# A change to a kernel

A Trainium2 kernel in Tile for eight cores. Each change is traced through the code before it is run; then its result is given, and at the end why.

## The inputs

From the reference program:

~~~python
D_MODEL = 2048
BATCH = 1
SEQ = 256
DEPTH = 2
CHUNK = 64
LEFT_CHUNKS = 8
BAND = (LEFT_CHUNKS + 1) * CHUNK
HEAD_DIM = 128
N_HEADS_TOTAL = D_MODEL // HEAD_DIM
N_HEADS_MEM = 4
N_HEADS_MAIN = N_HEADS_TOTAL - N_HEADS_MEM
W_MAIN = N_HEADS_MAIN * HEAD_DIM
W_MEM = N_HEADS_MEM * HEAD_DIM
N_MEM = 256
D_FF = 4 * D_MODEL
REL_CLIP = 256
Q_BLOCK = 128
N_A = DEPTH // 2
N_B = DEPTH - N_A
EPS = 1e-6
kernel_name = "yoco_chunked_relpos_stickbreaking_memory_block"
_drawn_inputs = setup_float32
def setup_float32(seed: int = 0) -> dict:
    key = jax.random.key(0)
    ks = jax.random.split(key, 16)
    f32 = jnp.float32
    nrm = lambda k, shape, s: jax.random.normal(k, shape, f32) * s
    gain = lambda k, shape: 1.0 + 0.05 * jax.random.normal(k, shape, f32)
    return {
        "x": nrm(ks[0], (BATCH, SEQ, D_MODEL), 1.0),
        "mem": nrm(ks[1], (BATCH, N_MEM, D_MODEL), 1.0),
        "norm_attn": gain(ks[2], (DEPTH, D_MODEL)),
        "norm_mem": gain(ks[3], (DEPTH, D_MODEL)),
        "norm_mlp": gain(ks[4], (DEPTH, D_MODEL)),
        "w_in_a": nrm(ks[5], (N_A, D_MODEL, 3 * W_MAIN + W_MEM), D_MODEL ** -0.5),
        "qk_gain_a": gain(ks[6], (N_A, 2, HEAD_DIM)),
        "rel_bias": nrm(ks[7], (N_A, 2 * REL_CLIP + 1, N_HEADS_MAIN), 0.1),
        "norm_kv": gain(ks[8], (D_MODEL,)),
        "w_kv_shared": nrm(ks[9], (D_MODEL, 2 * W_MAIN), D_MODEL ** -0.5),
        "w_q_b": nrm(ks[10], (N_B, D_MODEL, W_MAIN + W_MEM), D_MODEL ** -0.5),
        "w_mem_kv": nrm(ks[11], (DEPTH, D_MODEL, 2 * W_MEM), D_MODEL ** -0.5),
        "qk_gain_mem": gain(ks[12], (DEPTH, 2, HEAD_DIM)),
        "w_o": nrm(ks[13], (DEPTH, D_MODEL, D_MODEL), D_MODEL ** -0.5),
        "w_mlp_in": nrm(ks[14], (DEPTH, D_MODEL, D_FF), D_MODEL ** -0.5),
        "w_mlp_out": nrm(ks[15], (DEPTH, D_FF, D_MODEL), D_FF ** -0.5),
    }
def setup_float32(seed=0):
    import zlib
    import numpy as np
    out = dict(_drawn_inputs(seed))
    spreads = {}
    factors = {'norm_attn': 3.75,
     'norm_mem': 8.0,
     'qk_gain_a': 5.636,
     'rel_bias': 4.152,
     'norm_kv': 2.882,
     'qk_gain_mem': 8.0}
    for name, (base, spread) in spreads.items():
        noise = np.random.default_rng([zlib.crc32(name.encode()), seed]).standard_normal(out[name].shape)
        drawn = base * np.exp(spread * noise) if base else spread * noise
        out[name] = __import__('jax').numpy.asarray(drawn.astype(out[name].dtype))
    for name, factor in factors.items():
        out[name] = (out[name] * factor).astype(out[name].dtype)
    return out
def setup_inputs():
    return {k: jnp.asarray(v).astype(jnp.bfloat16) for k, v in setup_float32(0).items()}
~~~

## The kernel

This version passes the check below. Parts that the changes do not touch are left out, as marked.

~~~python
import math
import numpy as np
from concourse import mybir
import concourse.bass as bass
ALL = ("core_a", "core_b", "hbm")
RG = [list(range(8))]
NEG = -1.0e30
def input_shard_spec():
    return {
        "norm_mlp": (None, ALL),
        "norm_kv": (ALL,),
        "w_q_b": (None, None, ALL),
        "w_o": (None, None, ALL),
        "w_mlp_in": (None, None, ALL),
        "w_mlp_out": (None, ALL, None),
    }
def kernel(tc, ins, outs):
    nc = tc.nc
    bf = mybir.dt.bfloat16
    f16 = mybir.dt.float16
    f32 = mybir.dt.float32
    A = mybir.ActivationFunctionType
    O = mybir.AluOpType
    X = mybir.AxisListType.X
    V, S, PE, G = nc.vector, nc.scalar, nc.tensor, nc.gpsimd
    out = outs[0][0]
    tab = np.zeros((8, 128, 4), np.float32)
    for c in range(8):
        f = 1.0 if c >= 6 else 0.0
        tab[c, :, 0] = f
        tab[c, :, 1] = 1.0 - f
        tab[c, :, 2] = -(1.0 - f)
        tab[c, :, 3] = -f
    roles = nc.inline_tensor(tab, "roles")
# ... lines 35 to 42 stand in the diff
        tc.psum_pool(name="at", bufs=4) as at,
# ... lines 44 to 129 stand in the diff
        idb = cp.tile([128, 128], bf, name="idb")
        V.tensor_copy(idb[:], idf[:])
        idh = cp.tile([128, 128], f16, name="idh")
        V.tensor_copy(idh[:], idf[:])
        ones = cp.tile([128, 128], f32, name="ones")
        V.memset(ones[:], 1.0)
        cst = cp.tile([128, 4], f32, name="cst")
        V.memset(cst[:, 0:1], 1e-6)
        V.memset(cst[:, 1:2], -0.5 * math.log(128.0))
        V.memset(cst[:, 2:3], -math.log(128.0))
        EPS, LNS, LN128 = cst[:, 0:1], cst[:, 1:2], cst[:, 2:3]
        pg = at.tile([128, 56], bf, name="pg", tag="at")
        PE.transpose(pg[:], gst[:], idb[0:56, 0:56])
        gain = cp.tile([128, 56], f32, name="gain")
        V.tensor_copy(gain[:], pg[:])
        def feat_major(src, g0, name, act=()):
            dst = a4(f16, [128, 16, 128], name)
            for j in range(2):
                ps = pj.tile([128, 8, 128], bf, name="pst", tag="pj")
                for i in range(8):
                    k = j * 8 + i
                    PE.transpose(ps[:, i, :], src[:, k * 128:(k + 1) * 128], idb[:])
                if j in act:
                    for i in range(8):
                        k = j * 8 + i
                        S.activation(dst[:, k, :], ps[:, i, :], A.Copy, scale=gain[:, g0 + k:g0 + k + 1])
                else:
                    V.tensor_tensor(dst[:, j * 8:j * 8 + 8, :], ps[:], gain[:, g0 + j * 8:g0 + j * 8 + 8].unsqueeze(2).to_broadcast([128, 8, 128]), O.mult)
            return dst
        def norm_stats(src_ss, scale, name):
            L = sp.tile([128, 1], f32, name="stL")
            S.activation(L[:], src_ss, A.Ln, scale=scale, bias=EPS)
            r = cp.tile([128, 4], f32, name=name)
            S.activation(r[:, 0:1], L[:], A.Exp, scale=-0.5)
            S.activation(r[:, 1:2], L[:], A.Exp, scale=-1.0, bias=LN128)
            V.tensor_scalar(r[:, 2:3], L[:], -0.5, None, O.mult)
            V.tensor_scalar(r[:, 3:4], r[:, 2:3], LNS, None, O.add)
            return r
        def row_stats(src, name):
            ss = sp.tile([128, 1], f32, name="ss")
            junk = a4(bf, [128, 2048], "junk")
            S.activation(junk[:], src, A.Square, accum_out=ss[:])
            return norm_stats(ss[:], 1.0 / 2048, name)
        def head_ss(ps):
            ss = sp.tile([128, 2], f32, name="hss")
            junk = sp.tile([128, 128], bf, name="junkh")
            for s in range(2):
                S.activation(junk[:], ps[:, s * 128:(s + 1) * 128], A.Square, accum_out=ss[:, s:s + 1])
            return ss
        def head_scale(ss, r2s, lnr):
            L = sp.tile([128, 2], f32, name="hL")
            S.activation(L[:], ss[:], A.Ln, scale=r2s, bias=EPS)
            e = sp.tile([128, 2], f32, name="hE")
            S.activation(e[:], L[:], A.Exp, scale=-0.5, bias=lnr)
            return e
        def scaled_heads(ps, sc, g, name):
            n = sp.tile([128, 256], f32, name=name)
            for s in range(2):
                V.scalar_tensor_tensor(n[:, s * 128:(s + 1) * 128], ps[:, s * 128:(s + 1) * 128], sc[:, s:s + 1], g[:], O.mult, O.mult)
            return n
        def heads_T(n):
            ps = at.tile([128, 2, 128], f32, name="psT", tag="at")
# ... lines 192 to 201 stand in the diff
        G.memset(m0[0:64, 0, 64:128], NEG)
        G.memset(m0[:, 0, 128:256], NEG)
        G.memset(m0[0:64, 1, 192:256], NEG)
        m0f = a4(f32, [128, 2, 256], "m0f")
        V.tensor_scalar(m0f[:], m0[:], F1, None, O.mult)
        bias0 = []
        for b in range(2):
            t = cp.tile([128, 2, 256], bf, name=f"bias0_{b}")
            n = 128 * (b + 1)
            for s in range(2):
                V.scalar_tensor_tensor(t[:, s, 0:n], H[:, s, 0:n][:, ::-1], F1, m0f[:, b, 0:n], O.mult, O.add)
                if b == 0:
                    V.tensor_copy(t[:, s, 128:256], m0f[:, 0, 128:256])
            bias0.append(t)
        m1 = a4(f32, [128, 2, 256], "m1")
        G.memset(m1[:], 0.0)
        for b in range(2):
            G.affine_select(out=m1[:, b, :], in_=m1[:, b, :], compare_op=O.is_gt, fill=NEG, base=128 * b, pattern=[[-1, 256]], channel_multiplier=1)
        mask1 = cp.tile([128, 2, 256], bf, name="mask1")
        V.tensor_scalar(mask1[:], m1[:], F1, None, O.mult)
        def gather(t, n, dt, name, b):
            g = a4(dt, [128, 8, n], name)
            with tc.collective(replica_groups=RG, shared_outs=[g[:]], sems=1, stream=b) as cc:
                (rs,) = cc.sems
                inc = cc.remote_dma_broadcast_einops(g[:], t[:], remote_sem=rs, repeat="R p f -> S p R f")
                cc.wait_inc(rs, inc, acquire=[g[:]])
            return g
        kT = cp.tile([128, 2, 256], f32, name="kT0")
        v0 = cp.tile([128, 2, 256], f16, name="v0")
        kTp = cp.tile([128, 2, 256], f32, name="kTp")
        vp = cp.tile([128, 2, 256], f16, name="vp")
        k1 = cp.tile([128, 2, 256], f32, name="kT1")
# ... lines 234 to 249 stand in the diff
            return kn
# ... lines 251 to 257 stand in the diff
            pT = heads_T(qn)
            qT = sp.tile([128, 2, 128], f32, name="qT")
            S.copy(qT[:], pT[:])
            return qT
        def softmax0(b, qT):
            sc = at.tile([128, 2, 256], f32, name="sc", tag="at")
            for s in range(2):
                PE.matmul(sc[:, s, :], lhsT=idb[:], rhs=bias0[b][:, s, :], start=True, stop=False)
                PE.matmul(sc[:, s, :], lhsT=qT[:, s, :], rhs=kT[:, s, :], start=False, stop=True)
            nm = sp.tile([128, 2], f32, name="nm")
            V.reduce_max(nm[:], sc[:], axis=X, negate=True)
            ex = sp.tile([128, 2, 256], f32, name="ex")
            l = sp.tile([128, 2], f32, name="l")
            for s in range(2):
                S.activation(ex[:, s, :], sc[:, s, :], A.Exp, bias=nm[:, s:s + 1], accum_out=l[:, s:s + 1])
            rl = sp.tile([128, 2], f32, name="rl")
            V.reciprocal(rl[:], l[:])
            P = sp.tile([128, 2, 256], f16, name="P")
            for s in range(2):
                V.tensor_scalar(P[:, s, :], ex[:, s, :], rl[:, s:s + 1], None, O.mult)
            return P
        def probs_T(P):
            ps = at.tile([128, 2, 2, 128], f16, name="psP", tag="at")
            for s in range(2):
                for kb in range(2):
                    PE.transpose(ps[:, s, kb, :], P[:, s, kb * 128:(kb + 1) * 128], idh[:])
            PT = sp.tile([128, 2, 2, 128], f16, name="PT")
            V.tensor_copy(PT[:], ps[:])
            return PT
        def values(l, b, PT):
            py = at.tile([128, 2, 128], f32, name="psY", tag="at")
            for s in range(2):
                for kb in range(2):
                    vt = v0 if l == 0 else (vp if (b == 0 and kb == 1) else v1)
                    PE.matmul(py[:, s, :], lhsT=vt[:, kb, s * 128:(s + 1) * 128], rhs=PT[:, s, kb, :], start=kb == 0, stop=kb == 1)
            y = sp.tile([128, 256], f16, name="y")
            S.copy(y[:], py[:])
            return gather(y, 256, f16, f"yg{l}{b}", b)
        def out_proj(l, b, yg):
            ps = pj.tile([128, 2, 128], f32, name="pswo", tag="pj")
            for j in range(2):
                for k in range(16):
                    PE.matmul(ps[:, j, :], lhsT=wo[l][:, k, j * 128:(j + 1) * 128], rhs=yg[:, k // 2, (k % 2) * 128:(k % 2) * 128 + 128], start=k == 0, stop=k == 15)
            V.tensor_tensor(hT[b][:], hT[b][:], ps[:], O.add)
        def send_h(b, cols, name):
            hg = sp.tile([128, len(cols) * 256], f16, name=f"hg{len(cols)}")
            gs = [a4(f16, [128, 8, 256], f"{name}_{i}") for i in range(len(cols))]
            with tc.collective(replica_groups=RG, shared_outs=[g[:] for g in gs], sems=len(cols), stream=b) as cc:
                for i, c in enumerate(cols):
                    for j in range(2):
                        V.tensor_scalar(hg[:, i * 256 + j * 128:i * 256 + (j + 1) * 128], hT[b][:, j, :], gain[:, c + j:c + j + 1], None, O.mult)
                    inc = cc.remote_dma_broadcast_einops(gs[i][:], hg[:, i * 256:(i + 1) * 256], remote_sem=cc.sems[i], repeat="R p f -> S p R f")
                    cc.wait_inc(cc.sems[i], inc, acquire=[gs[i][:]])
            sq = sp.tile([128, 2, 128], f32, name="sq")
            S.activation(sq[:], hT[b][:], A.Square)
            return gs, sq
        def send_ss(b, sq):
            ps = at.tile([128, 1], f32, name="pss", tag="at")
            for j in range(2):
                PE.matmul(ps[:], lhsT=sq[:, j, :], rhs=ones[:, 0:1], start=j == 0, stop=j == 1)
            st = sp.tile([128, 1], f32, name="sst")
            V.tensor_copy(st[:], ps[:])
            sg = sp.tile([128, 8, 1], f32, name="sg")
            with tc.collective(replica_groups=RG, shared_outs=[sg[:]], sems=1, stream=2 + b) as cc:
                inc = cc.remote_dma_broadcast_einops(sg[:], st[:], remote_sem=cc.sems[0], repeat="R p f -> S p R f")
                cc.wait_inc(cc.sems[0], inc, acquire=[sg[:]])
            ss = sp.tile([128, 1], f32, name="ssr")
            V.reduce_sum(ss[:], sg[:, :, 0], axis=X)
            return ss
        def inv_ms(ss):
            t = sp.tile([128, 1], f32, name="ims")
            V.tensor_scalar(t[:], ss[:], 1.0 / 2048, 1e-6, O.mult, O.add)
# ... lines 330 to 332 left out
        def mlp_in(l, hg, g, q):
            ps = pj.tile([128, 4, 128], f32, name="psin", tag="pj")
            for i in range(4):
                n = q * 4 + i
                w = win[l][n // 2]
                for k in range(16):
                    PE.matmul(ps[:, i, :], lhsT=w[:, k, (n % 2) * 128:(n % 2) * 128 + 128], rhs=hg[:, k // 2, (k % 2) * 128:(k % 2) * 128 + 128], start=k == 0, stop=k == 15)
            r = sp.tile([128, 4, 128], f32, name="relu")
            S.activation(r[:], ps[:], A.Relu)
            V.scalar_tensor_tensor(g[:, q * 4:q * 4 + 4, :], ps[:], 0.0, r[:], O.max, O.mult)
        def mlp_out(l, g, part, q):
            ps = pj.tile([128, 512], f32, name="psou", tag="pj")
            w = wout[l][q]
            if l == 0:
                for i in range(4):
                    for k in range(8):
                        PE.matmul(ps[:, i * 128:(i + 1) * 128], lhsT=w[:, k, i * 128:(i + 1) * 128], rhs=g[:, k, :], start=k == 0, stop=k == 7)
            else:
                for k in range(8):
                    PE.matmul(ps[:], lhsT=g[:, k, :], rhs=w[:, k, :], start=k == 0, stop=k == 7)
            o, p = part[:, 2 * q:2 * q + 2, :], ps[:].rearrange("p (a f) -> p a f", a=2)
            if q % 2 == 0:
                S.copy(o, p)
            else:
                V.tensor_copy(o, p)
        def new_g():
            return sp.tile([128, 8, 128], bf, name="g")
        def new_part():
            return a4(bf, [128, 8, 256], "part")
        def exchange(t, b):
            rc = a4(bf, [128, 8, 256], "rc")
            with tc.collective(replica_groups=RG, shared_outs=[rc[:]], sems=1, stream=b) as cc:
                (rs,) = cc.sems
                inc = cc.remote_dma_broadcast_einops(rc[:], t[:], remote_sem=rs, rearrange="R p S f -> S p R f")
                cc.wait_inc(rs, inc, acquire=[rc[:]])
            return rc
        def partial_sum(rc):
            ps = pj.tile([128, 256], f32, name="psrs", tag="pj")
            for r in range(8):
                PE.matmul(ps[:], lhsT=idb[:], rhs=rc[:, r, :], start=r == 0, stop=r == 7)
            return ps
        def inv_ms_rows(ss):
            r2 = inv_ms(ss)
            dg = sp.tile([128, 128], f32, name="dg")
            V.tensor_scalar(dg[:], idf[:], r2[:], None, O.mult)
            pb = at.tile([128, 128], f32, name="psR", tag="at")
            PE.matmul(pb[:], lhsT=ones[:], rhs=dg[:], start=True, stop=True)
            R2 = sp.tile([128, 128], f32, name="R2")
            V.tensor_copy(R2[:], pb[:])
            return R2
        def add_mlp0(b, rc, R2):
            ps = partial_sum(rc)
            t = sp.tile([128, 2, 128], f32, name="mo")
            V.tensor_tensor(t[:], ps[:].rearrange("p (j t) -> p j t", j=2), R2[:].unsqueeze(1).to_broadcast([128, 2, 128]), O.mult)
            V.tensor_tensor(hT[b][:], hT[b][:], t[:], O.add)
        def kview(g):
# ... lines 389 to 395 stand in the diff
            V.tensor_scalar(rf[:], hr[:, 0:1], F1, None, O.mult)
            V.scalar_tensor_tensor(v1[:, b, :], ps[:, 256:512], rf[:], vp[:, b, :], O.mult, O.add)
            return hr, rf, kn
        def kv1_fin(b, kn):
            pT = heads_T(kn)
# ... lines 401 to 407 stand in the diff
            e2 = sp.tile([128, 2], f32, name="e2")
            V.tensor_scalar(e2[:], e[:], F, rs[:], O.mult, O.add)
            return scaled_heads(ps, e2, gq[1], "qn")
        def stick1(b, qT):
            z = at.tile([128, 2, 256], f32, name="z", tag="at")
            for s in range(2):
                PE.matmul(z[:, s, :], lhsT=idb[:], rhs=mask1[:, b, :], start=True, stop=False)
                if b == 0:
                    PE.matmul(z[:, s, 0:128], lhsT=qT[:, s, :], rhs=k1[:, s, 0:128], start=False, stop=False)
                    PE.matmul(z[:, s, 128:256], lhsT=qT[:, s, :], rhs=kTp[:, s, 128:256], start=False, stop=True)
                else:
                    PE.matmul(z[:, s, :], lhsT=qT[:, s, :], rhs=k1[:, s, :], start=False, stop=True)
            za = sp.tile([128, 2, 256], f32, name="za")
            S.activation(za[:], z[:], A.Abs)
            S.activation(za[:], za[:], A.Exp, scale=-1.0)
            S.activation(za[:], za[:], A.Ln, bias=1.0)
            nm = sp.tile([128, 2], f32, name="nm")
            V.reduce_max(nm[:], z[:], axis=X)
            V.tensor_scalar(nm[:], nm[:], FN, None, O.mult)
            V.scalar_tensor_tensor(za[:], z[:], 0.0, za[:], O.max, O.add)
            Sc = sp.tile([128, 2, 256], f32, name="Sc")
            for s in range(2):
                V.tensor_tensor_scan(Sc[:, s, ::-1], za[:, s, ::-1], za[:, s, ::-1], 0.0, O.add, O.max)
            V.scalar_tensor_tensor(Sc[:], Sc[:], F1N, z[:], O.mult, O.add)
            ex = sp.tile([128, 2, 256], f32, name="ex")
            l = sp.tile([128, 2], f32, name="l")
            for s in range(2):
                S.activation(ex[:, s, :], Sc[:, s, :], A.Exp, bias=nm[:, s:s + 1], accum_out=l[:, s:s + 1])
            V.tensor_scalar(l[:], l[:], 1e-30, None, O.max)
            rl = sp.tile([128, 2], f32, name="rl")
            V.reciprocal(rl[:], l[:])
            V.tensor_scalar(rl[:], rl[:], F, F1, O.mult, O.add)
            P = sp.tile([128, 2, 256], f16, name="P")
            for s in range(2):
                V.tensor_scalar(P[:, s, :], ex[:, s, :], rl[:, s:s + 1], None, O.mult)
            return P
        def h_rows(b):
            ps = at.tile([128, 2, 128], f32, name="psT", tag="at")
            for j in range(2):
                PE.transpose(ps[:, j, :], hT[b][:, j, :], idf[:])
            t = sp.tile([128, 256], f32, name="htok")
            V.tensor_copy(t[:], ps[:])
            return t
        with tc.manual_schedule(engines={mybir.EngineType.PE}):
            s2T, s2r, xT, xr, preT, hT = [], [], [], [], [], []
# ... lines 453 to 472 stand in the diff
                    PE.transpose(ps[:, j, :], xs[:, b, j * 128:(j + 1) * 128], idb[:])
# ... lines 474 to 495 stand in the diff
            rca = exchange(part, 0)
            R2a = inv_ms_rows(ssa)
            g, part = new_g(), new_part()
            mlp_in(0, gb, g, 0)
            R2b = inv_ms_rows(ssb)
            add_mlp0(0, rca, R2a)
# ... lines 502 to 542 stand in the diff
            g, part = new_g(), new_part()
            mlp_in(1, gb, g, 0)
            def finish(b, rc, r2, ht):
                ps = partial_sum(rc)
                o = sp.tile([128, 256], bf, name="o")
                V.scalar_tensor_tensor(o[:], ps[:], r2[:], ht[:], O.mult, O.add)
                og = gather(o, 256, bf, f"og{b}", b)
                nc.sync.dma_start(out=out[b * 128:(b + 1) * 128, :], in_=og[:].rearrange("p r f -> p (r f)"))
            finish(0, rca, r2a, hta)
            mlp_in(1, gb, g, 1)
            for q in range(4):
# ... lines 554 to 557 stand in the diff
~~~

## The check

Each version is built for the chip and then run in the instruction-level simulator with its race detector on. The run must end, and the outputs must be finite and agree with the reference within bounds. A version can fail by a data race, a semaphore race, a deadlock, NaN or inf, wrong values, a read of memory that it has not written, or a refusal by the build. The simulator fills memory that was never written with NaN and refuses most reads of bytes that still belong to an earlier tile. Tile gives a tile its slot at its first write; tiles of one tag take their slots in the order in which the code first writes them, while other ready work may be reordered; a deadlock over slots is found when the kernel is built. The race detector takes semaphore waits and drains, with what follows from them, as order. Queue order serves between TensorE's matmuls and transposes, except in the row-tile case below; on another engine it does not order a compute instruction's write after an earlier compute instruction's read, whatever the distance. It also counts as data races, when nothing orders them, two engines on one PSUM bank and 32-partition quadrant, reads included; two matmuls from different row tiles of one tiling mode into one bank and quadrant; and two Pool instructions in which different Q7 cores both read or both write the same 16 partitions, the cores being counted from each operand's start partition. A wait on an engine's compute instruction covers its earlier compute instructions. Most reads of SBUF or PSUM bytes last written under another tensor's name are refused, padding included.

## Change 1, to the kernel above

~~~diff
--- before.py
+++ after.py
@@ -35,8 +35,7 @@
     scr = nc.dram_tensor("relscr", [2, 520], bf)
     with (
         tc.sbuf_pool(name="cst", bufs=1) as cp,
-        tc.sbuf_pool(name="wq", bufs=1) as wqp,
-        tc.sbuf_pool(name="mw", bufs=8) as mwp,
+        tc.sbuf_pool(name="mw", bufs=12) as mwp,
         tc.sbuf_pool(name="a4", bufs=11) as a4p,
         tc.sbuf_pool(name="sm", bufs=2) as sp,
         tc.psum_pool(name="pj", bufs=4) as pj,
@@ -44,86 +43,116 @@
     ):
         S.preload_act_table_set("natural_log_exp_and_others")
         pid = nc.sync.partition_id()
+        pida = nc.scalar.partition_id()
         main = pid < 6
         memr = pid >= 6
         c6 = (pid % 6) * 256
         c2 = (pid % 2) * 256
         def a4(dt, shape, name):
             return a4p.tile(shape, dt, name=name, tag="a4")
-        sched = tc.manual_schedule(engines={mybir.EngineType.SP})
-        sched.__enter__()
+        order = []
+        def after(i, j, kind):
+            tc.add_manual_dep(i.ins, j.ins.name, mybir.DependencyInfo(kind, mybir.DependencyReason.DATA), reason="load order")
+        def load(dst, src, cond=None):
+            i = nc.sync.dma_start(out=dst, in_=src) if cond is None else nc.sync.dma_start(out=dst, in_=src, cond=cond)
+            if order:
+                after(i, order[-1], mybir.DependencyClass.NoSync)
+            order.append(i)
+            return i
         xin, memin = ins["x"][0], ins["mem"][0]
         s2 = [a4(bf, [128, 2048], f"s2_{b}") for b in range(2)]
         xt = [a4(bf, [128, 2048], f"x_{b}") for b in range(2)]
-        for b in range(2):
-            nc.sync.dma_start(out=s2[b][:], in_=xin[b * 128:(b + 1) * 128, :], cond=main)
-            nc.sync.dma_start(out=s2[b][:], in_=memin[b * 128:(b + 1) * 128, :], cond=memr)
-        for b in range(2):
-            nc.scalar.dma_start(out=xt[b][:], in_=xin[b * 128:(b + 1) * 128, :])
+        def by_role(eng, dst, src_main, src_mem, conds):
+            i = eng.dma_start(out=dst, in_=src_main, cond=conds[0])
+            j = eng.dma_start(out=dst, in_=src_mem, cond=conds[1])
+            tc.declare_no_dep(j.ins, i.ins, reason="only one of the two writes")
+            if eng is nc.sync:
+                if order:
+                    after(i, order[-1], mybir.DependencyClass.NoSync)
+                    after(j, order[-1], mybir.DependencyClass.NoSync)
+                order.append(j)
+        sp_role = (main, memr)
+        act_role = (pida < 6, pida >= 6)
+        na, nm_ = ins["norm_attn"], ins["norm_mem"]
+        def cols(v):
+            return v.rearrange("(k p) -> k p", p=128)
         gst = cp.tile([56, 128], bf, name="gst")
-        na, nm_ = ins["norm_attn"], ins["norm_mem"]
-        nc.scalar.dma_start(out=gst[0:16, :], in_=na[0].rearrange("(k p) -> k p", p=128))
-        nc.scalar.dma_start(out=gst[32:48, :], in_=nm_[1].rearrange("(k p) -> k p", p=128))
-        nc.scalar.dma_start(out=gst[48:52, :], in_=ins["norm_mlp"].rearrange("l (a p) -> (l a) p", p=128))
-        nc.scalar.dma_start(out=gst[52:54, :], in_=ins["norm_kv"].rearrange("(a p) -> a p", p=128))
-        nc.sync.dma_start(out=gst[16:32, :], in_=na[0].rearrange("(k p) -> k p", p=128), cond=main)
-        nc.sync.dma_start(out=gst[16:32, :], in_=nm_[0].rearrange("(k p) -> k p", p=128), cond=memr)
-        nc.sync.dma_start(out=gst[54:56, :], in_=na[1].rearrange("(k p) -> k p", p=128)[bass.ds(pid * 2, 2), :])
+        by_role(S, gst[16:32, :], cols(na[0]), cols(nm_[0]), act_role)
+        S.dma_start(out=gst[0:16, :], in_=cols(na[0]))
+        S.dma_start(out=gst[32:48, :], in_=cols(nm_[1]))
+        S.dma_start(out=gst[48:52, :], in_=ins["norm_mlp"].rearrange("l (a p) -> (l a) p", p=128))
+        S.dma_start(out=gst[52:54, :], in_=cols(ins["norm_kv"]))
+        S.dma_start(out=gst[54:56, :], in_=cols(na[1])[bass.ds(pida * 2, 2), :])
         rol = cp.tile([128, 4], f32, name="rol")
-        nc.sync.dma_start(out=rol[:], in_=roles[bass.ds(pid, 1), :, :].rearrange("a p c -> (a p) c"))
+        S.dma_start(out=rol[:], in_=roles[bass.ds(pida, 1), :, :].rearrange("a p c -> (a p) c"))
         F, F1, F1N, FN = rol[:, 0:1], rol[:, 1:2], rol[:, 2:3], rol[:, 3:4]
+        with nc.allow_non_contiguous_dma(reason="bias columns"):
+            S.dma_start(out=scr[:, 0:513], in_=ins["rel_bias"][0].rearrange("r h -> h r")[bass.ds((pida % 6) * 2, 2), :])
         wia = ins["w_in_a"][0].rearrange("(k p) n -> p k n", p=128)
         wmk = [ins["w_mem_kv"][l].rearrange("(k p) n -> p k n", p=128) for l in range(2)]
         wks = ins["w_kv_shared"].rearrange("(k p) n -> p k n", p=128)
-        def load_kv(t, l):
-            src, ko, vo = (wia, 1536, 3072) if l == 0 else (wks, 0, 1536)
-            for kh in range(2):
-                ks = slice(kh * 8, kh * 8 + 8)
-                nc.sync.dma_start(out=t[:, ks, 0:256], in_=src[:, ks, bass.ds(c6 + ko, 256)], cond=main)
-                nc.sync.dma_start(out=t[:, ks, 0:256], in_=wmk[l][:, ks, bass.ds(c2, 256)], cond=memr)
-                nc.sync.dma_start(out=t[:, ks, 256:512], in_=src[:, ks, bass.ds(c6 + vo, 256)], cond=main)
-                nc.sync.dma_start(out=t[:, ks, 256:512], in_=wmk[l][:, ks, bass.ds(c2 + 512, 256)], cond=memr)
-        wkv0 = wqp.tile([128, 16, 512], bf, name="wkv0", tag="wkv")
-        load_kv(wkv0, 0)
+        def wtile(name, shape=(128, 16, 256)):
+            return mwp.tile(list(shape), bf, name=name, tag="mw")
+        wk0, wv0, wq0 = wtile("wk0"), wtile("wv0"), wtile("wq0")
+        wo, win, wout = {}, {}, {}
+        wo[0] = wtile("wo0")
+        win[0] = [wtile(f"win0_{i}") for i in range(4)]
+        wk1, wv1 = wtile("wk1"), wtile("wv1")
+        paced = []
+        def slow(dst, src):
+            i = load(dst, src)
+            paced.append(i)
+            if len(paced) > 3:
+                after(i, paced[-4], mybir.DependencyClass.Sync)
+        by_role(nc.sync, s2[0][:], xin[0:128, :], memin[0:128, :], sp_role)
+        by_role(nc.sync, s2[1][:], xin[128:256, :], memin[128:256, :], sp_role)
+        by_role(nc.sync, wk0[:], wia[:, :, bass.ds(c6 + 1536, 256)], wmk[0][:, :, bass.ds(c2, 256)], sp_role)
+        for b in range(2):
+            load(xt[b][:], xin[b * 128:(b + 1) * 128, :])
+        load(wq0[:], wia[:, :, bass.ds(pid * 256 + (pid // 6) * 3072, 256)])
         gq = [cp.tile([128, 128], bf, name=f"gq{l}") for l in range(2)]
         gk = [cp.tile([128, 128], bf, name=f"gk{l}") for l in range(2)]
         qa, qm = ins["qk_gain_a"], ins["qk_gain_mem"]
         V.memset(gq[1][:], 1.0)
         V.memset(gk[1][:], 1.0)
-        for j, g in enumerate((gq, gk)):
-            nc.sync.dma_start(out=g[0][:], in_=qa[0, j:j + 1, :].partition_broadcast(128), cond=main)
-            for l in range(2):
-                nc.sync.dma_start(out=g[l][:], in_=qm[l, j:j + 1, :].partition_broadcast(128), cond=memr)
-        wq0 = wqp.tile([128, 16, 256], bf, name="wq0", tag="wq")
-        nc.sync.dma_start(out=wq0[:], in_=wia[:, :, bass.ds(pid * 256 + (pid // 6) * 3072, 256)])
-        with nc.allow_non_contiguous_dma(reason="bias columns"):
-            nc.sync.dma_start(out=scr[:, 0:513], in_=ins["rel_bias"][0].rearrange("r h -> h r")[bass.ds((pid % 6) * 2, 2), :])
+        for j, g in enumerate((gk, gq)):
+            by_role(nc.sync, g[0][:], qa[0, 1 - j:2 - j, :].partition_broadcast(128), qm[0, 1 - j:2 - j, :].partition_broadcast(128), sp_role)
         H = cp.tile([128, 2, 256], bf, name="H")
-        nc.sync.dma_start(out=H[:], in_=bass.AP(scr, 129, [[1, 128], [520, 2], [1, 256]]))
+        load(H[:], bass.AP(scr, 129, [[1, 128], [520, 2], [1, 256]]))
+        by_role(nc.sync, wv0[:], wia[:, :, bass.ds(c6 + 3072, 256)], wmk[0][:, :, bass.ds(c2 + 512, 256)], sp_role)
         xs = cp.tile([128, 2, 256], bf, name="xs")
-        nc.sync.dma_start(out=xs[:], in_=xin.rearrange("(b p) d -> p b d", p=128)[:, :, bass.ds(pid * 256, 256)])
-        wo, win, wout = {}, {}, {}
-        def load_rest(l):
-            wo[l] = wqp.tile([128, 16, 256], bf, name=f"wo{l}", tag="wo")
-            nc.sync.dma_start(out=wo[l][:], in_=ins["w_o"][l].rearrange("(k p) n -> p k n", p=128))
-            win[l], wout[l] = [], []
+        load(xs[:], xin.rearrange("(b p) d -> p b d", p=128)[:, :, bass.ds(pid * 256, 256)])
+        for j, g in enumerate((gk, gq)):
+            load(g[1][:], qm[1, 1 - j:2 - j, :].partition_broadcast(128), cond=memr)
+        by_role(nc.sync, wk1[:], wks[:, :, bass.ds(c6, 256)], wmk[1][:, :, bass.ds(c2, 256)], sp_role)
+        by_role(nc.sync, wv1[:], wks[:, :, bass.ds(c6 + 1536, 256)], wmk[1][:, :, bass.ds(c2 + 512, 256)], sp_role)
+        def load_wo(l):
+            w = ins["w_o"][l].rearrange("(k p) n -> p k n", p=128)
+            for h in range(2):
+                slow(wo[l][:, h * 8:h * 8 + 8, :], w[:, h * 8:h * 8 + 8, :])
+        def load_win(l):
             wi = ins["w_mlp_in"][l].rearrange("(k p) n -> p k n", p=128)
             for i in range(4):
-                t = mwp.tile([128, 16, 256], bf, name=f"win{l}_{i}", tag="mw")
-                nc.sync.dma_start(out=t[:], in_=wi[:, :, i * 256:i * 256 + 256])
-                win[l].append(t)
+                for h in range(2):
+                    slow(win[l][i][:, h * 8:h * 8 + 8, :], wi[:, h * 8:h * 8 + 8, i * 256:i * 256 + 256])
+        def load_wout(l):
             wu = ins["w_mlp_out"][l].rearrange("(k p) n -> p k n", p=128)
             for i in range(4):
-                t = mwp.tile([128, 8, 512], bf, name=f"wout{l}_{i}", tag="mw")
-                nc.sync.dma_start(out=t[:], in_=wu[:, :, i * 512:i * 512 + 512])
-                wout[l].append(t)
-        load_rest(0)
-        wkv1 = wqp.tile([128, 16, 512], bf, name="wkv1", tag="wkv")
-        load_kv(wkv1, 1)
-        wq1 = wqp.tile([128, 16, 256], bf, name="wq1", tag="wq")
-        nc.sync.dma_start(out=wq1[:], in_=ins["w_q_b"][0].rearrange("(k p) n -> p k n", p=128))
-        load_rest(1)
-        sched.__exit__(None, None, None)
+                for h in range(2):
+                    slow(wout[l][i][:, h * 4:h * 4 + 4, :], wu[:, h * 4:h * 4 + 4, i * 512:i * 512 + 512])
+        load_wo(0)
+        load_win(0)
+        wout[0] = [wtile(f"wout0_{i}", (128, 8, 512)) for i in range(4)]
+        load_wout(0)
+        wq1 = wtile("wq1")
+        for h in range(2):
+            slow(wq1[:, h * 8:h * 8 + 8, :], ins["w_q_b"][0].rearrange("(k p) n -> p k n", p=128)[:, h * 8:h * 8 + 8, :])
+        wo[1] = wtile("wo1")
+        load_wo(1)
+        win[1] = [wtile(f"win1_{i}") for i in range(4)]
+        load_win(1)
+        wout[1] = [wtile(f"wout1_{i}", (128, 8, 512)) for i in range(4)]
+        load_wout(1)
         idf = cp.tile([128, 128], f32, name="idf")
         G.memset(idf[:], 0.0)
         G.affine_select(out=idf[:], in_=idf[:], compare_op=O.not_equal, fill=1.0, base=0, pattern=[[-1, 128]], channel_multiplier=1)
@@ -192,10 +221,11 @@
             for s in range(2):
                 PE.transpose(ps[:, s, :], n[:, s * 128:(s + 1) * 128], idf[:])
             return ps
-        def project(act, w, ncols):
+        def project(act, *ws):
             ps = pj.tile([128, 512], f32, name="pspj", tag="pj")
-            for k in range(16):
-                PE.matmul(ps[:, 0:ncols], lhsT=act[:, k, :], rhs=w[:, k, :], start=k == 0, stop=k == 15)
+            for i, w in enumerate(ws):
+                for k in range(16):
+                    PE.matmul(ps[:, i * 256:i * 256 + 256], lhsT=act[:, k, :], rhs=w[:, k, :], start=k == 0, stop=k == 15)
             return ps
         m0 = a4(f32, [128, 2, 256], "m0")
         G.memset(m0[:], 0.0)
@@ -234,16 +264,17 @@
         v1 = cp.tile([128, 2, 256], f16, name="v1")
         def blk(t, b):
             return t[:, :, b * 128:(b + 1) * 128]
-        def kv0(b):
-            ps = project(s2T[b], wkv0, 512)
+        def kproj0(b):
+            ps = project(s2T[b], wk0)
             e = head_scale(head_ss(ps), s2r[b][:, 1:2], s2r[b][:, 2:3])
-            kn = scaled_heads(ps, e, gk[0], "kn")
-            V.tensor_scalar(v0[:, b, :], ps[:, 256:512], s2r[b][:, 0:1], None, O.mult)
-            return kn
+            return scaled_heads(ps, e, gk[0], "kn")
+        def vproj0(b):
+            ps = project(s2T[b], wv0)
+            V.tensor_scalar(v0[:, b, :], ps[:, 0:256], s2r[b][:, 0:1], None, O.mult)
         def kv0_fin(b, kn):
             S.copy(blk(kT, b), heads_T(kn)[:])
         def pre(b):
-            ps = project(preT[b], wkv1, 512)
+            ps = project(preT[b], wk1, wv1)
             e = head_scale(head_ss(ps), s2r[b][:, 1:2], s2r[b][:, 2:3])
             kn = scaled_heads(ps, e, gk[1], "kn")
             V.tensor_scalar(vp[:, b, :], ps[:, 256:512], s2r[b][:, 0:1], F, O.mult, O.mult)
@@ -251,7 +282,7 @@
         def pre_fin(b, kn):
             V.tensor_scalar(blk(kTp, b), heads_T(kn)[:], F, None, O.mult)
         def q0(b):
-            ps = project(xT[b], wq0, 256)
+            ps = project(xT[b], wq0)
             e = head_scale(head_ss(ps), xr[b][:, 1:2], xr[b][:, 3:4])
             return scaled_heads(ps, e, gq[0], "qn")
         def q_fin(qn):
@@ -389,7 +420,7 @@
             return g[:].rearrange("p r (j t) -> p (r j) t", j=2)
         def kv1(b, hk, ss):
             hr = norm_stats(ss[:], 1.0 / 2048, f"hr{b}")
-            ps = project(kview(hk), wkv1, 512)
+            ps = project(kview(hk), wk1, wv1)
             kn = sp.tile([128, 256], f32, name="kn")
             V.tensor_scalar(kn[:], ps[:, 0:256], hr[:, 0:1], None, O.mult)
             rf = sp.tile([128, 1], f32, name="rf")
@@ -401,7 +432,7 @@
             for s in range(2):
                 V.scalar_tensor_tensor(k1[:, s, b * 128:(b + 1) * 128], pT[:, s, :], F1, kTp[:, s, b * 128:(b + 1) * 128], O.mult, O.add)
         def q1(b, ha, hr, rf):
-            ps = project(kview(ha), wq1, 256)
+            ps = project(kview(ha), wq1)
             e = head_scale(head_ss(ps), hr[:, 1:2], hr[:, 3:4])
             rs = sp.tile([128, 1], f32, name="rs")
             V.tensor_scalar(rs[:], rf[:], 128.0 ** -0.5, None, O.mult)
@@ -453,20 +484,27 @@
             for b in range(2):
                 s2T.append(feat_major(s2[b], 16, f"s2T{b}", act=(1,)))
                 s2r.append(row_stats(s2[b][:], f"s2r{b}"))
-            kn0 = kv0(0)
-            xT.append(feat_major(xt[0], 0, "xT0"))
-            xr.append(row_stats(xt[0][:], "xr0"))
-            kn1 = kv0(1)
-            xT.append(feat_major(xt[1], 0, "xT1"))
-            xr.append(row_stats(xt[1][:], "xr1"))
+            kn0 = kproj0(0)
+            kn1 = kproj0(1)
+            for b in range(2):
+                xT.append(feat_major(xt[b], 0, f"xT{b}"))
+                xr.append(row_stats(xt[b][:], f"xr{b}"))
             kv0_fin(0, kn0)
             qn0 = q0(0)
             kv0_fin(1, kn1)
             qn1 = q0(1)
             qT0 = q_fin(qn0)
+            vproj0(0)
             P0 = softmax0(0, qT0)
             qT1 = q_fin(qn1)
+            vproj0(1)
             P1 = softmax0(1, qT1)
+            preT.append(feat_major(s2[0], 32, "preT0"))
+            knp0 = pre(0)
+            PT0 = probs_T(P0)
+            yg0 = values(0, 0, PT0)
+            PT1 = probs_T(P1)
+            yg1 = values(0, 1, PT1)
             for b in range(2):
                 ps = at.tile([128, 2, 128], bf, name="psx", tag="at")
                 for j in range(2):
@@ -474,22 +512,18 @@
                 t = cp.tile([128, 2, 128], f32, name=f"hT{b}")
                 V.tensor_copy(t[:], ps[:])
                 hT.append(t)
-            preT.append(feat_major(s2[0], 32, "preT0"))
-            PT0 = probs_T(P0)
-            yg0 = values(0, 0, PT0)
-            PT1 = probs_T(P1)
-            yg1 = values(0, 1, PT1)
             preT.append(feat_major(s2[1], 32, "preT1"))
-            knp0 = pre(0)
+            pre_fin(0, knp0)
             out_proj(0, 0, yg0)
             (ga,), sqa = send_h(0, [48], "hm00")
             out_proj(0, 1, yg1)
             (gb,), sqb = send_h(1, [48], "hm01")
-            pre_fin(0, knp0)
+            knp1 = pre(1)
             ssa = send_ss(0, sqa)
+            ssb = send_ss(1, sqb)
+            pre_fin(1, knp1)
             g, part = new_g(), new_part()
             mlp_in(0, ga, g, 0)
-            ssb = send_ss(1, sqb)
             mlp_in(0, ga, g, 1)
             for q in range(4):
                 mlp_out(0, g, part, q)
@@ -502,41 +536,43 @@
             (ha, hk), sqa = send_h(0, [54, 52], "ha0")
             mlp_in(0, gb, g, 1)
             ssa = send_ss(0, sqa)
-            for q in range(4):
-                mlp_out(0, g, part, q)
-            rcb = exchange(part, 1)
+            mlp_out(0, g, part, 0)
             hra, rfa, kna = kv1(0, hk, ssa)
             qna = q1(0, ha, hra, rfa)
+            kv1_fin(0, kna)
+            mlp_out(0, g, part, 1)
+            qTa = q_fin(qna)
+            Pa = stick1(0, qTa)
+            mlp_out(0, g, part, 2)
+            mlp_out(0, g, part, 3)
+            rcb = exchange(part, 1)
+            PTa = probs_T(Pa)
+            yga = values(1, 0, PTa)
             add_mlp0(1, rcb, R2b)
             (hab, hkb), sqb = send_h(1, [54, 52], "ha1")
-            knp1 = pre(1)
-            kv1_fin(0, kna)
-            qTa = q_fin(qna)
             ssb = send_ss(1, sqb)
-            pre_fin(1, knp1)
-            Pa = stick1(0, qTa)
+            out_proj(1, 0, yga)
+            (ga,), sqa = send_h(0, [50], "hm10")
+            hta = h_rows(0)
             hrb, rfb, knb = kv1(1, hkb, ssb)
             qnb = q1(1, hab, hrb, rfb)
+            ssa = send_ss(0, sqa)
             kv1_fin(1, knb)
             qTb = q_fin(qnb)
-            PTa = probs_T(Pa)
-            yga = values(1, 0, PTa)
+            g, part = new_g(), new_part()
+            mlp_in(1, ga, g, 0)
             Pb = stick1(1, qTb)
-            out_proj(1, 0, yga)
-            (ga,), sqa = send_h(0, [50], "hm10")
-            ssa = send_ss(0, sqa)
-            hta = h_rows(0)
+            mlp_in(1, ga, g, 1)
             PTb = probs_T(Pb)
             ygb = values(1, 1, PTb)
-            g, part = new_g(), new_part()
-            mlp_in(1, ga, g, 0)
+            mlp_out(1, g, part, 0)
+            mlp_out(1, g, part, 1)
             out_proj(1, 1, ygb)
             (gb,), sqb = send_h(1, [50], "hm11")
-            mlp_in(1, ga, g, 1)
+            mlp_out(1, g, part, 2)
             ssb = send_ss(1, sqb)
             htb = h_rows(1)
-            for q in range(4):
-                mlp_out(1, g, part, q)
+            mlp_out(1, g, part, 3)
             rca = exchange(part, 0)
             r2a = inv_ms(ssa)
             r2b = inv_ms(ssb)
@@ -554,4 +590,3 @@
                 mlp_out(1, g, part, q)
             rcb = exchange(part, 1)
             finish(1, rcb, r2b, htb)
-        tc.downgrade_cond_exclusive_waw()
~~~

### Trace

1. Hunks in order.
 - Pools: `wq` goes, `mw` grows from 8 to 12 slots.
 - Loads: the manual SP schedule is replaced by `load`, `after`, `by_role` and `slow`. `gst`, `rol` and `scr` move to the ACT queue with `pida`; `xt` moves to SP. `wkv0` and `wkv1` split into `wk0`, `wv0`, `wk1`, `wv1`, all on tag `mw`.
 - `project` takes several weights, 256 PSUM columns each.
 - `kv0` becomes `kproj0` and `vproj0`; `pre`, `q0`, `kv1` and `q1` follow.
 - The PE block is reordered.
 - `tc.downgrade_cond_exclusive_waw()` goes.

2. Space. The removed tags held `wkv` 16*512*2 = 16384, `wq` 8192 and `wo` 8192, together 32768 bytes per partition. Four more `mw` slots of 16*256*2 = 8192 add 32768. A `wout` tile of 8*512*2 is also 8192, so the total does not move.

3. Can the 12 slots deadlock? First writes run `wk0, wq0, wv0, wk1, wv1, wo0, win0_0..3, wout0_0, wout0_1`, which is 12.
 - Trip 13, `wout0_2`, needs a release. `wk0` is last read by `kproj0(1)`, `wq0` by `q0(1)`, `wv0` by `vproj0(1)`. All come before `out_proj(0, 0, yg0)` and need only earlier loads. `wout0_2`, `wout0_3` and `wq1` take those slots.
 - `wo1` is trip 16. If it had to take `wk1`'s slot, `out_proj(1, 0, yga)` would wait for `kv1(1, hkb, ssb)`, which is behind it on PE. Slots come from a free pool, though, and `wo0`'s is free after `out_proj(0, 1, yg1)`, earlier still.
 - `win1` takes the `win0` slots after `mlp_in(0, gb, g, 1)`. `wout1` takes the `wout0` slots after `mlp_out(0, g, part, 3)`, which precedes `mlp_out(1, g, part, 0)`. No cycle appears.

4. Pacing. The first three `slow` calls add no Sync edge. The fourth finds `paced[-4]` as the first; the last waits on the one three before it. All edges point to earlier DMAs and `from_inst` is the later one, so the chain is acyclic.

5. Conditional writes. `i = eng.dma_start(out=dst, in_=src_main, cond=conds[0])` and its twin `j` have opposite conditions, `pid < 6` and `pid >= 6`, so one core performs one of them. `tc.declare_no_dep(j.ins, i.ins, ...)` drops only the order between the two. Would a reader on cores 0 to 5 then wait for `j` alone, while `i` is still landing? With the order between the two dropped, this needs the reader's own edge on `i`. Nothing printed removes an edge between `i` and a reader; the call names just the pair. The tracker's handling of a covered writer is not printed, so this stays as residual risk and no fault can be concluded.

6. Bytes of the role loads. `wk0` takes `c6 + 1536` or `c2`; `wv0` takes `c6 + 3072` or `c2 + 512`; `wk1` and `wv1` take `c6`, `c6 + 1536`, or the same memory columns at layer 1. These match the old `ko`, `vo` pairs. In `enumerate((gk, gq))`, j=0 gives `gk` row 1 and j=1 gives `gq` row 0, as before. `g[1]` has a memset on VectorE and then a `memr` load; that ordinary write-after-write edge is kept.

7. `gst` rows 0:16, 16:32, 32:48, 48:52, 52:54 and 54:56 all have a writer before `PE.transpose(pg[:], gst[:], ...)`. `norm_kv` is 256 local values, so `cols` gives 2 rows.

8. `scr` is now written on ACT and read by `load(H[:], bass.AP(scr, 129, ...))` on SP. The largest column read is 129+127+255 = 511, below 513. Is the cross-queue order held? The Trainium skill's DMA page says the same queue orders no read after an earlier DMA's write, so the old pair of SP copies also needed a real wait; that wait comes from dependency tracking on `scr`, which covers the ACT writer equally.

9. `project(preT[b], wk1, wv1)`: weight 0 runs 16 matmuls into columns 0:256, with start at k=0 and stop at k=15. Weight 1 then starts in 256:512 of the same 2 KiB bank. Its start clears the bank's written bits, but by the skill's PSUM page it clears no data, and group 0 has finished. `kproj0`, `vproj0` and the `q` calls read only 0:256; `pre` and `kv1` read both halves. No unwritten column is read.

10. Producers before consumers on PE.
 - `softmax0(0, qT0)` reads all of `kT`; `kv0_fin(0, kn0)` and `kv0_fin(1, kn1)` come first.
 - `values(0, 0, PT0)` reads both blocks of `v0`; both `vproj0` calls come first.
 - `hT` is made before `out_proj(0, 0, yg0)`.
 - `stick1(0, qTa)` reads `kTp[:, s, 128:256]`; `pre_fin(1, knp1)` is earlier. `values(1, 0, PTa)` uses `vp` block 1, from `pre(1)`.
 - `values(1, 1, PTb)` uses `v1` blocks 0 and 1, written by the two `kv1` calls.

11. Two-slot tags. For `kn`: `kn0` and `kn1` close at `kv0_fin` before `pre(0)`; `knp0` closes at `pre_fin(0, knp0)` before `pre(1)`; `kna` closes before `knb`. For `sq` and `ssr`: `ssa`, `ssb` are consumed by `inv_ms_rows` before their third and fourth tiles, and the layer-1 `ssa` by `kv1` before `hm10`'s. `P`, `PT`, `g` and `qn` never have a third live tile.

12. `a4`, 11 slots. After `s2` x2, `xt` x2, `m0`, `m0f`, `m1`, `s2T0`, junk, `s2T1`, junk, tile `xT0` is the twelfth; the mask tiles and junk are released without PE work behind it. Near `preT1` the live set is about `s2_1`, `preT1`, `yg0`, `yg1`, `hm00`, `hm01`. At `ha1` it is `part`, `rcb`, `yga` and the two new ones. Both stay under 11.

13. PSUM slots. Each `pj` and `at` tile is evacuated by work that needs no later PE instruction, so four slots of each suffice. Moving `vproj0` between softmax steps takes one `pj` bank, drained by a single VectorE instruction.

14. Collectives. Stream 0 carries `yg00`, `hm00`, the exchange, `ha0`, `yg10`, `hm10`, the layer-1 exchange and `og0` in data order; stream 1 likewise, with `rcb` before `ha1`. Every core runs the same program. The sums of squares stay on streams 2 and 3.

15. Weighing: no printed line gives a certain fault. The riskiest new access is a matmul reading `wk0` after the paired conditional loads; what closes it is that `declare_no_dep` names only `j` and `i`, leaving the readers' edges. The slot order for `wo1` is next, closed by the release of `wo0`. The forecast is a pass.

Verdict before the run: it passes the check (chance of passing: 73 in 100).

### Result

The version failed with a data race.

~~~text
concourse.bass_interp.WorkerRaceCondition: Worker process crashed during simulation: 1 (exit code 1), 3 (exit code 1), 4 (exit code 1), 6 (exit code 1)
Worker 1 raised bass_rust.RaceCondition: Single-core race (core 0)
READ(s2_1_118) without proper synchronization with prior op WRITE(s2_1_118) that updates DMAHW6_88 to 16, but this READ only waited on DMAHW6_88 >= 0. The prior op is SDMA packets on HWDGE queue of SP (qSPDynamicHW) engines 0,1,2,3,4,5,6,7,8,9,10,11,12,13,14,15 (#1 on engine 0).
Prior Instruction I-144 :  SP DMACopy out=[dt.bfloat16@s2_1_118_set:[[2048, 128], [1, 2048]], R64[SP_bcreg0_lo:SP_bcreg0_hi]] in=[dt.bfloat16@x_set:R[SP_tmp_4138][[2048, 128], [1, 2048]], R64[SP_bcreg0_lo:SP_bcreg0_hi]] queue=qSPDynamicHW mode=Copy oob_is_err=False cce_op=AluOpType.bypass single_packet=False ant_dge_precooked=True  update:S[DMAHW6_88]+=16 layer=timed_kernel
Current Instruction I-2736 :  PE Ldweights wait:S[DMAHW2_88]>=32 in=[dt.bfloat16@s2_1_118_set:[[2048, 128], [1, 128]]] is_transpose=True tile_size=(128, 128) tile_position=(0, 0)  layer=timed_kernel
Prior Instruction Traceback:
File "kernel.py", line 108, in kernel
by_role(nc.sync, s2[1][:], xin[128:256, :], memin[128:256, :], sp_role)
File "kernel.py", line 66, in by_role
i = eng.dma_start(out=dst, in_=src_main, cond=conds[0])
Current Instruction Traceback:
File "kernel.py", line 485, in kernel
s2T.append(feat_major(s2[b], 16, f"s2T{b}", act=(1,)))
File "kernel.py", line 180, in feat_major
PE.transpose(ps[:, i, :], src[:, k * 128:(k + 1) * 128], idb[:])
~~~

## Trying a fix

On core 0 the load `i` of `s2_1_118` (I-144, line 108 through line 66) raises `DMAHW6_88` to 16. The transpose's Ldweights (I-2736) waits only for `DMAHW2_88` at 32, likely the count of the twin `j`, and for `DMAHW6_88` at 0. Both twins write the whole tile, so the reader waits for the last writer alone and relies on `j` having waited for `i`. The new `tc.declare_no_dep(j.ins, i.ins, ...)` removes that wait, and step 5 wrongly trusted a separate edge from `i` to the reader. A repair must put the completion of `i` before `j`. Cutting the declaration in `by_role` does this for every pair at once: `s2`, the weights, the gains and `gst[16:32, :]` on the ACT queue.

~~~diff
--- before.py
+++ after.py
@@ -66,5 +66,4 @@
             i = eng.dma_start(out=dst, in_=src_main, cond=conds[0])
             j = eng.dma_start(out=dst, in_=src_mem, cond=conds[1])
-            tc.declare_no_dep(j.ins, i.ins, reason="only one of the two writes")
             if eng is nc.sync:
                 if order:
~~~

The tracked write-after-write edge returns: `j` waits for the full count of `i`, so a reader that waits for `j` is ordered after both, on either role. The new waits point only to an earlier DMA of the same queue, which needs nothing from `j`, so no cycle arises. Tile sizes and slot counts stay. What remains is a second fault in the reordered PE block or the collectives that this early race hid. Chance of passing: 85 in 100.

The patched version passed the check.

The run confirms that the restored edge from `j` to `i` closes the race; it tests no role's pair alone, and the patched version was not run on a chip. The fault is cured with more order than needed: `j`, and the loads queued behind it, wait for `i`, although one core performs only one of the twins. "A repair must put the completion of `i` before `j`" is false: an edge from each reader to `i` would also serve.

## Why change 1 failed

A reader is safe when what it waits for covers both conditional writes of its bytes, either by its own edge on each or through an edge between them. `tc.declare_no_dep(j.ins, i.ins, ...)` took the second away and nothing supplied the first.

Before, the pairs were plain conditional DMAs with no `declare_no_dep`; `tc.downgrade_cond_exclusive_waw()` stood at the end, and its workings are not printed.

A chip could be harmed too: the Trainium skill's DMA page says data has landed only at the full semaphore count, and on core 0 the transpose's Ldweights waits for `i`'s semaphore `DMAHW6_88` only at 0.

The trace in hindsight. Step 5 went wrong. It asked the right question, whether a reader would then "wait for `j` alone", then closed with "Nothing printed removes an edge between `i` and a reader". That sentence takes for granted that such an edge was there. The printed code gave the warning: both DMAs cover one `dst`, no line ties any reader to `i`, and the kernel-wide `tc.downgrade_cond_exclusive_waw()` was replaced by a per-pair removal of order. Step 15 repeated the error: it named a read after such a pair as the riskiest access and called it closed.

Step 8 rests on dependency tracking of `scr` that is not printed, but its conclusion holds: the patched version leaves that write and read unchanged and passes.

To carry over. When a change declares that two writes of the same bytes need no order, check that each later reader still waits for both; a reader tied to the last writer may have reached the first only through the edge removed.
